# A change to a kernel

A Trainium2 kernel in Tile. Each change is traced through the code before it is run; then its result is given, and at the end why.

## The inputs

From the reference program:

~~~python
D_MODEL = 1024
BATCH = 1
SEQ = 512
DEPTH = 2
ROPE_THETA = 500000.0
EPS = 1e-6
NEG = -1e30
Q_BLOCK = 128
GROUP_WIDTH = D_MODEL // 4
D_MIX = 4 * GROUP_WIDTH
MLA_HEADS = 4
MLA_NOPE = 64
MLA_ROPE = 32
MLA_QK = MLA_NOPE + MLA_ROPE
MLA_V = GROUP_WIDTH // MLA_HEADS
MLA_Q_RANK = 256
MLA_KV_RANK = 128
CONV_WIDTH = 3
SG_CHUNK = 128
SG_GROUPS = 4
SG_GDIM = GROUP_WIDTH // SG_GROUPS
MOBA_HEADS = 4
MOBA_HD = GROUP_WIDTH // MOBA_HEADS
MOBA_ROT = MOBA_HD // 4
MOBA_BLOCK = 256
MOBA_TOPK = 3
SPLIT_SIZES = (
    MLA_Q_RANK, MLA_KV_RANK, MLA_ROPE, GROUP_WIDTH,
    GROUP_WIDTH, GROUP_WIDTH, GROUP_WIDTH, GROUP_WIDTH,
    GROUP_WIDTH, GROUP_WIDTH, GROUP_WIDTH,
    GROUP_WIDTH, GROUP_WIDTH, GROUP_WIDTH, GROUP_WIDTH,
)
D_IN = 3488
kernel_name = "hybrid_parallel_mla_conv_sgmlp_moba"
_drawn_inputs = setup_inputs
def setup_inputs(seed: int = 0) -> dict:
    key = jax.random.key(seed)
    ks = jax.random.split(key, 24)
    L, D, GW = DEPTH, D_MODEL, GROUP_WIDTH
    f32 = jnp.float32
    def nrm(k, shape, scale):
        return jax.random.normal(k, shape, f32) * scale
    def gain(k, shape):
        return 1.0 + 0.05 * jax.random.normal(k, shape, f32)
    x = jax.random.normal(ks[0], (BATCH, SEQ, D), f32)
    offset = jax.random.randint(ks[1], (BATCH, 1), 0, 4096, dtype=jnp.int32)
    positions = (offset + jnp.arange(SEQ, dtype=jnp.int32)[None, :]).astype(jnp.int32)
    return {
        "x": x,
        "positions": positions,
        "norm_g": gain(ks[2], (L, D)),
        "w_in": nrm(ks[3], (L, D, D_IN), D ** -0.5),
        "mla_q_norm_g": gain(ks[4], (L, MLA_Q_RANK)),
        "mla_w_uq": nrm(ks[5], (L, MLA_Q_RANK, MLA_HEADS * MLA_QK), MLA_Q_RANK ** -0.5),
        "mla_kv_norm_g": gain(ks[6], (L, MLA_KV_RANK)),
        "mla_w_ukv": nrm(ks[7], (L, MLA_KV_RANK, MLA_HEADS * (MLA_NOPE + MLA_V)), MLA_KV_RANK ** -0.5),
        "mla_q_g": gain(ks[8], (L, MLA_QK)),
        "mla_k_nope_g": gain(ks[9], (L, MLA_NOPE)),
        "mla_k_rope_g": gain(ks[10], (L, MLA_ROPE)),
        "conv_w": nrm(ks[11], (L, CONV_WIDTH, GW), CONV_WIDTH ** -0.5),
        "sg_ln_g": gain(ks[12], (L, GW)),
        "sg_ln_b": nrm(ks[13], (L, GW), 0.02),
        "sg_w": nrm(ks[14], (L, SG_GROUPS, SG_CHUNK, SG_CHUNK), SG_CHUNK ** -0.5),
        "sg_b": 1.0 + nrm(ks[15], (L, SG_GROUPS, SG_CHUNK), 0.1),
        "moba_q_g": gain(ks[16], (L, MOBA_HD)),
        "moba_k_g": gain(ks[17], (L, MOBA_HD)),
        "w_out": nrm(ks[18], (L, D_MIX, D), D_MIX ** -0.5),
    }
def setup_inputs(seed=0):
    import zlib
    import numpy as np
    out = dict(_drawn_inputs(seed))
    spreads = {}
    factors = {'mla_q_norm_g': 8.0,
     'mla_kv_norm_g': 8.0,
     'mla_q_g': 8.0,
     'mla_k_nope_g': 8.0,
     'mla_k_rope_g': 8.0,
     'sg_ln_g': 4.139,
     'sg_ln_b': 8.0,
     'moba_q_g': 8.0,
     'moba_k_g': 8.0}
    for name, (base, spread) in spreads.items():
        noise = np.random.default_rng([zlib.crc32(name.encode()), seed]).standard_normal(out[name].shape)
        drawn = base * np.exp(spread * noise) if base else spread * noise
        out[name] = __import__('jax').numpy.asarray(drawn.astype(out[name].dtype))
    for name, factor in factors.items():
        out[name] = (out[name] * factor).astype(out[name].dtype)
    return out
~~~

## The kernel

This version passes the check below. Parts that the changes do not touch are left out, as marked.

~~~python
from contextlib import ExitStack
import heapq
import math
import concourse.bass as bass
import concourse.tile as tile
from concourse import mybir
from concourse.masks import make_identity
from concourse._compat import with_exitstack
F32 = mybir.dt.float32
F32R = mybir.dt.float32r
I32 = mybir.dt.int32
AF = mybir.ActivationFunctionType
ALU = mybir.AluOpType
AX = mybir.AxisListType
P = 128
S = 512
NT = S // P
D = 1024
KT = D // P
DEPTH = 2
D_IN = 3488
GW = 256
EPS = 1e-6
BIG = 1e30
THETA = 500000.0
TWO_PI = 6.283185307179586
NRAW, NW, NT2 = 2, 6, 9
WSLACK = 0.0
AHEAD = 4
NWARM, NWARM2 = 3, 1
ROPET, MIXT = 7000.0, 23000.0
ROPEB, ROPEV = 400.0, 200.0
EARLY = ('sq0', 'sq1', 'sq2')
YORDER, YCUT = (2, 3, 0, 1, 4, 6, 5, 7), 6
WORDER = (1, 0, 2, 3)
TAIL = ((0, 256), (256, 512))
C_CQ, C_KV, C_GA, C_CH, C_CB, C_CC, C_GB = 0, 256, 416, 672, 928, 1184, 1440
C_SU, C_SV, C_GC, C_MQ, C_MK, C_MV, C_GD = 1696, 1952, 2208, 2464, 2720, 2976, 3232
def dram(ap, offset, pattern):
    return bass.AP(tensor=ap.tensor, offset=ap.offset + offset, ap=pattern)
def split_const(v, bits):
    e = math.floor(math.log2(abs(v))) + 1
    q = 2.0 ** (e - bits)
    a = round(v / q) * q
    return a, v - a
class Event:
    def __init__(self):
        self.t, self.waiters = None, []
class Order:
    def __init__(self):
        self.now = 0.0
        self.clk = {"A": 0.0, "V": 0.0, "G": 0.0, "D": 0.0}
        self.heap, self.seq = [], 0
        self.slots = {}
    def spawn(self, gen, due=None, prio=0):
        heapq.heappush(self.heap, (self.now if due is None else due, prio, self.seq, gen))
        self.seq += 1
    def set(self, ev, t):
        ev.t = t
        for prio, gen in ev.waiters:
            self.spawn(gen, self.now, prio)
        ev.waiters = []
    def resume(self, prio, gen):
        try:
            w = next(gen)
        except StopIteration:
            return
        if isinstance(w, Event):
            if w.t is None:
                w.waiters.append((prio, gen))
            else:
                self.spawn(gen, self.now, prio)
        else:
            self.spawn(gen, w, prio)
    def run(self):
        while self.heap:
            due = [x for x in self.heap if x[0] <= self.now]
            if not due:
                self.now = self.heap[0][0]
                continue
            x = min(due, key=lambda y: (y[1], y[0], y[2]))
            self.heap.remove(x)
            heapq.heapify(self.heap)
            self.resume(x[1], x[3])
class Slots:
    def __init__(self, order, n, make):
        self.o, self.make, self.free = order, make, [0.0] * n
        self.ev = []
    def get(self, ch, *a):
        if self.free:
            self.free.sort()
            t = self.free.pop(0)
        else:
            e = Event()
            self.ev.append(e)
            yield e
            t = e.slot
        ch.t = max(ch.t, t)
        return self.make(*a)
    def put(self, ch):
        if self.ev:
            e = self.ev.pop(0)
            e.slot = ch.t
            self.o.set(e, self.o.now)
        else:
            self.free.append(ch.t)
LAT, PELAT, SLACK, PEMARGIN = 130.0, 220.0, 300.0, 80.0
def free_size(ap):
    n = 1
    for d in ap.shape[1:]:
        n *= d
    return n
class Chain:
    def __init__(self, o, t=None):
        self.o = o
        self.t = o.now if t is None else t
        self.pe_t = None
    def _emit(self, e, cost, f, a, k):
        while self.t > self.o.now + SLACK:
            yield self.t - SLACK
        self.o.clk[e] = max(self.o.clk[e], self.t, self.o.now) + cost
        self.t = self.o.clk[e] + LAT
        f(*a, **k)
    def act(self, f, *a, **k):
        extra = sum(1 for x in ("accum_out", "scale", "bias") if x in k and not isinstance(k[x], float))
        return self._emit("A", 93 + 0.834 * free_size(a[1]) + 93 * extra, f, a, k)
    def dve(self, f, *a, **k):
        src = k["in0"] if "in0" in k else a[1]
        ptr = 61 if "scalar" in k and not isinstance(k["scalar"], float) else 0
        return self._emit("V", 68 + ptr + 1.047 * free_size(src), f, a, k)
    def dve_fast(self, f, *a, **k):
        return self._emit("V", 130 + 0.525 * free_size(a[0]), f, a, k)
    def pool(self, f, *a, **k):
        return self._emit("G", 160 + 2.1 * free_size(a[0]), f, a, k)
    def pow(self, f, *a, **k):
        return self._emit("G", 300 + 165 * free_size(a[0]), f, a, k)
    def pe(self, cost, f, *a, **k):
        if self.t != self.pe_t:
            while self.t + PEMARGIN > self.o.now:
                yield self.t + PEMARGIN
        self.o.now += cost
        self.t = self.pe_t = self.o.now + PELAT
        f(*a, **k)
    def wait(self, ev):
        while ev.t is None:
            yield ev
        self.t = max(self.t, ev.t)
def cost(n):
    return max(n / 2.4, 107.0) + 2.0
@with_exitstack
def hybrid_trunk(ctx: ExitStack, tc: tile.TileContext, x, positions, norm_g, w_c, w_f, w_t, w_o, mla_q_norm_g,
# ... lines 152 to 154 left out
    V, A, G, PE = nc.vector, nc.scalar, nc.gpsimd, nc.tensor
    cst = ctx.enter_context(tc.tile_pool(name="cst", bufs=1))
    lay = ctx.enter_context(tc.tile_pool(name="lay", bufs=1))
    big = ctx.enter_context(tc.tile_pool(name="big", bufs=1))
    rawp = ctx.enter_context(tc.tile_pool(name="rawp", bufs=NRAW))
    wsp = ctx.enter_context(tc.tile_pool(name="wsp", bufs=NW))
    t2p = ctx.enter_context(tc.tile_pool(name="t2p", bufs=NT2))
    wk = ctx.enter_context(tc.tile_pool(name="wk", bufs=1))
    v4p = ctx.enter_context(tc.tile_pool(name="v4p", bufs=4))
    tkp = ctx.enter_context(tc.tile_pool(name="tkp", bufs=2))
    pp = ctx.enter_context(tc.tile_pool(name="pp", bufs=1))
    sm = ctx.enter_context(tc.tile_pool(name="sm", bufs=6))
    ps = ctx.enter_context(tc.tile_pool(name="ps", bufs=1, space=bass.MemoryType.PSUM))
    dr = ctx.enter_context(tc.tile_pool(name="dr", bufs=1, space=bass.MemoryType.DRAM))
    ctx.enter_context(tc.manual_schedule())
    o = Order()
    def psum_slots(tag, n):
        return Slots(o, n, lambda name: ps.tile([P, S], F32, tag=tag, bufs=n, name=name))
    accS, trS, sS = psum_slots("acc", 3), psum_slots("tr", 2), psum_slots("s", 3)
    t2S = Slots(o, NT2, lambda name, dt=F32: t2p.tile([P, S], dt, tag="t2", name=name))
    v4S = Slots(o, 4, lambda name, shape, dt: v4p.tile(shape, dt, tag="v4", name=name))
    ydS = Slots(o, 2, lambda name, shape, dt: big.tile(shape, dt, tag="yd", bufs=2, name=name))
    tkS = Slots(o, 2, lambda name, d: tkp.tile([P, NT, 4, d], F32, tag="tk", name=name))
    hS = Slots(o, 2, lambda name: wk.tile([P, D], F32, tag="h", bufs=2, name=name))
    yaS = Slots(o, 1, lambda name: wk.tile([P, S], F32, tag="ya", name=name))
    obS = Slots(o, 1, lambda name: wk.tile([P, S], F32, tag="ob", name=name))
    zzS = Slots(o, 1, lambda name: wk.tile([P, S + 2], F32, tag="zz", name=name))
    vnS = Slots(o, 1, lambda name: wk.tile([P, GW], F32, tag="vn", name=name))
    rbS = Slots(o, 1, lambda name: wk.tile([P, 2, 64], F32, tag="rb", name=name))
    def p_slots(tag, n, dt):
        return Slots(o, 1, lambda name: pp.tile([P, n], dt, tag=tag, name=name))
# ... lines 186 to 188 left out
    rawS = Slots(o, NRAW, lambda name: rawp.tile([P, 1024], F32, tag="raw", name=f"raw_{name}"))
    wS = Slots(o, NW, lambda name: (wsp.tile([P, 1024], F32R, tag="whi", name=f"whi_{name}"),
                                    wsp.tile([P, 1024], F32R, tag="wlo", name=f"wlo_{name}")))
    def split2(ch, hi, lo, src):
        yield from ch.act(A.activation, hi, src, AF.Copy)
        yield from ch.dve(V.tensor_tensor, lo, src, hi.bitcast(F32), op=ALU.subtract)
    def mm3(ch, n, dst, sh, sl, mh, ml, first, last):
        c = cost(n)
        yield from ch.pe(c, PE.matmul, dst, sh, mh, start=first, stop=False)
        yield from ch.pe(c, PE.matmul, dst, sh, ml, start=False, stop=False)
        yield from ch.pe(c, PE.matmul, dst, sl, mh, start=False, stop=last)
    def dma(ch, nbytes, dst, src):
        o.clk["D"] = max(o.clk["D"], ch.t) + nbytes / 360.0
        nc.sync.dma_start(dst, src)
        ch.t = o.clk["D"] + 2000.0
    x1d = dr.tile([S, D], F32, name="x1d")
    class Unit:
        def __init__(self, src, a, b, name):
            self.src, self.a, self.b, self.name = src, a, b, name
            self.loaded, self.ready, self.wanted = Event(), Event(), False
            self.slots = eS if name[:-2] in EARLY else wS
        def view(self):
            n = self.a * self.b
            return (self.hi[:, :n].rearrange("p (a b) -> p a b", a=self.a),
                    self.lo[:, :n].rearrange("p (a b) -> p a b", a=self.a))
    units, order = {}, []
    early = []
    def early_make(name):
        i = early.pop(0)
        return tuple(y[:, 2 * i:2 * i + 2, :].rearrange("p k n -> p (k n)") for y in (yTh, yTl))
    eS = Slots(o, 0, early_make)
    def early_put(ch):
        early[:] = [0, 1, 2]
        for _ in range(3):
            eS.put(ch)
    def add_unit(*a):
        u = Unit(*a)
        units[u.name] = u
        u.idx = len(order)
        order.append(u)
    FEATS = ["ga0", "ga1", "ch0", "ch1", "cb0", "cb1", "cc0", "cc1", "gb0", "gb1", "su0", "su1",
             "gc0", "gc1", "gd0", "gd1"]
    TOKS = {"sq": ("sv", "mq"), "kv": ("mk", "mv")}
    SEQ = ["sq", "ga0", "ga1", "kv", "su0", "gc0", "ch0", "cc0", "gd0", "gd1",
# ... lines 233 to 283 left out
    def unit(ch, name):
        u = units[name]
        for v in order[u.idx:u.idx + AHEAD]:
            v.wanted = True
        yield from ch.wait(u.ready)
        return u.view()
    LOAD_HOOKS = {}
    def shared(slots, n):
        left = [n]
        def put(ch):
            left[0] -= 1
            if left[0] == 0:
                slots.put(ch)
        return put
    nhalf = cst.tile([P, 16], F32, name="nhalf")
    G.memset(nhalf, -0.5)
    ident = cst.tile([P, P], F32, name="ident")
    make_identity(nc, ident)
    maskb = cst.tile([P, S], F32, name="maskb")
    cosT = cst.tile([P, NT, 16], F32, name="cosT")
    sinT = cst.tile([P, NT, 16], F32, name="sinT")
    hTh = big.tile([P, KT, S], F32R, name="hTh")
    hTl = big.tile([P, KT, S], F32R, name="hTl")
    yTh = big.tile([P, KT - 2, S], F32R, name="yTh")
    yTl = big.tile([P, KT - 2, S], F32R, name="yTl")
    G.memset(maskb, 0.0)
    G.affine_select(out=maskb[:, 384:512], in_=maskb[:, 384:512], pattern=[[-1, P]], base=0,
                    channel_multiplier=1, compare_op=ALU.is_ge, fill=BIG)
    junk = cst.tile([P, GW], F32, name="junk")
    posi = cst.tile([P, NT], I32, name="posi")
    posf = cst.tile([P, NT], F32, name="posf")
    inv = cst.tile([P, 16], F32, name="inv")
# ... lines 316 to 320 left out
        ch = Chain(o)
        sc = yield from t2S.get(ch, "rope_scratch")
        def carve(i):
            return sc[:, i * 64:(i + 1) * 64].rearrange("p (t i) -> p t i", t=NT)
# ... lines 325 to 327 left out
        def free_engine():
            while True:
                if ch.t > o.now + SLACK:
                    yield ch.t - SLACK
                if o.clk["V"] <= o.now + ROPEV:
                    return True
                if o.clk["G"] <= o.now + SLACK:
                    return False
                yield o.now + 60.0
        def dv(f, *a, **k):
            if (yield from free_engine()):
                yield from ch.dve(getattr(V, f), *a, **k)
            else:
                yield from ch.pool(getattr(G, f), *a, **k)
        def stt(out, in0, c, in1, op0, op1):
            if (yield from free_engine()):
                yield from ch.dve(V.scalar_tensor_tensor, out, in0=in0, scalar=c, in1=in1, op0=op0, op1=op1)
            else:
                yield from ch.pool(G.tensor_scalar, tmp, in0, c, None, op0=op0)
                yield from dv("tensor_tensor", out, tmp, in1, op=op1)
# ... lines 348 to 378 left out
    def bcast(src, offset, n, name):
        tl = lay.tile([P, n], F32, tag=name, name=name)
        nc.sync.dma_start(tl, dram(src, offset, [[0, P], [1, n]]))
        return tl
    class Layer:
        pass
    def load_norm_gain(L):
        ch = Chain(o)
        L.ng = []
        for c in (0, 512):
            g = yield from t2S.get(ch, f"ng{c}_{L.l}")
            dma(ch, P * 2048, g, dram(norm_g, L.l * D + c, [[0, P], [1, 512]]))
            L.ng.append(g)
        o.set(L.ng_ev, ch.t)
    def load_params(L):
        l = L.l
        L.cg = lay.tile([P, 384], F32, tag="cg_b", name="cg_b")
        nc.sync.dma_start(L.cg[:, 0:256], dram(mla_q_norm_g, l * 256, [[0, P], [1, 256]]))
        nc.sync.dma_start(L.cg[:, 256:384], dram(mla_kv_norm_g, l * 128, [[0, P], [1, 128]]))
        L.gq = bcast(mla_q_g, l * 96, 96, "gq_b")
        L.gk = bcast(mla_k_nope_g, l * 64, 64, "gk_b")
        L.gr = bcast(mla_k_rope_g, l * 32, 32, "gr_b")
        L.lg = bcast(sg_ln_g, l * GW, GW, "lg_b")
        L.lb = bcast(sg_ln_b, l * GW, GW, "lb_b")
        L.dq = bcast(moba_q_g, l * 64, 64, "dq_b")
        L.dk = bcast(moba_k_g, l * 64, 64, "dk_b")
        L.sgb = lay.tile([P, 4], F32, tag="sgb", name="sgb")
        nc.sync.dma_start(L.sgb, dram(sg_b, l * 512, [[1, P], [P, 4]]))
        L.cw = lay.tile([P, 2, 3], F32, tag="cw", name="cw")
        for j in range(3):
            nc.sync.dma_start(L.cw[:, :, j], dram(conv_w, (l * 3 + j) * GW, [[1, P], [P, 2]]))
        L.par_t = o.now + 4000.0
        L.ssq = lay.tile([P, NT, 3], F32, tag="ssq", name="ssq")
        L.krt = lay.tile([P, NT, 32], F32, tag="krt", name="krt")
        def scale():
            ch = Chain(o, L.par_t)
            yield from ch.pool(G.tensor_scalar, L.gq, L.gq, -(96 ** -0.5), None, op0=ALU.mult)
            yield from ch.pool(G.tensor_scalar, L.dq, L.dq, -0.125, None, op0=ALU.mult)
        o.spawn(scale(), None if L.l else MIXT, 2)
    layers = []
    for l in range(DEPTH):
        L = Layer()
        L.l = l
        L.ng_ev = Event()
        L.hT = [[Event(), Event()] for _ in range(NT)]
        L.xss = [cst.tile([P, 4], F32, name=f"xss{t}_{l}") for t in range(NT)]
        L.qd = [Event() for _ in range(NT)]
        L.kd = [Event() for _ in range(NT)]
        L.stat = [Event() for _ in range(NT)]
        L.Vt, L.Mt, L.gates, L.gate_ev, L.MD = {}, {}, {}, {}, {}
        L.md_ev = {n: [Event() for _ in range(NT)] for n in ("mq", "mk", "mv")}
        L.vt_ev = [Event() for _ in range(NT)]
        L.y = [Event() for _ in range(KT)]
        L.xr = [Event() for _ in range(NT)]
        L.vn_ev = [Event() for _ in range(NT)]
        L.u, L.u_ev, L.b, L.b_ev = {}, {}, {}, {}
        L.mix_ev, L.mla_ev, L.QK_ev = Event(), Event(), Event()
        L.x = [None] * NT
        for n in ("ga0", "ga1", "gd0", "gd1"):
            L.gate_ev[n] = Event()
        for j in range(2):
            L.u_ev[j] = Event()
            L.b_ev[j] = [Event() for _ in range(3)]
        layers.append(L)
    def pow_rstd(ch, dst, src, n):
        return ch.pow(G.tensor_tensor, dst, src, nhalf[:, :n], op=ALU.pow)
    def square_half(ch, L, t, c, junk, xx):
        yield from ch.act(A.activation, junk, xx[:, c * 512:(c + 1) * 512], AF.Square, scale=D ** -0.5,
                          accum_out=L.xss[t][:, c:c + 1])
    def pre_norm(L, t, xx, t0, release):
        ch = Chain(o, t0)
        s1 = L.xss[t]
        yield from ch.pool(G.tensor_scalar, s1[:, 2:3], s1[:, 0:1], s1[:, 1:2], EPS, op0=ALU.add, op1=ALU.add)
        yield from pow_rstd(ch, s1[:, 3:4], s1[:, 2:3], 1)
        yield from ch.wait(L.ng_ev)
        h = yield from hS.get(ch, f"h{t}_{L.l}")
# ... lines 455 to 462 left out
        if t == NT - 1:
            for _ in range(2):
                (t2S if L.l else sS).put(ch)
        def half(c):
            c2 = Chain(o, tps[c])
            tp = yield from trS.get(c2, f"hT{t}_{c}_{L.l}")
            for k in range(4):
                kt = c * 4 + k
                yield from c2.pe(109.0, PE.transpose, tp[:, k * P:(k + 1) * P], h[:, kt * P:(kt + 1) * P], ident)
            hput(c2)
            yield from split2(c2, hTh[:, c * 4:c * 4 + 4, t * P:(t + 1) * P],
                              hTl[:, c * 4:c * 4 + 4, t * P:(t + 1) * P], tp.rearrange("p (k n) -> p k n", k=4))
            trS.put(c2)
            o.set(L.hT[t][c], c2.t)
        for c in range(2):
            o.spawn(half(c))
    def rope(ch, x1, x2, cb, sb, nh, nd, name):
        tab = yield from rbS.get(ch, f"rb{name}")
        n = nh * nd
        ta = tab[:, 0, :n].rearrange("p (h d) -> p h d", h=nh)
        tb = tab[:, 1, :n].rearrange("p (h d) -> p h d", h=nh)
        on_dve = o.clk["V"] + ROPEB < max(o.clk["G"], ch.t)
        for out_, in0, in1, op in ((ta, x2, sb, ALU.mult), (tb, x1, sb, ALU.mult), (x1, x1, cb, ALU.mult),
                                   (x2, x2, cb, ALU.mult), (x1, x1, ta, ALU.subtract), (x2, x2, tb, ALU.add)):
            if on_dve:
                yield from ch.dve(V.tensor_tensor, out_, in0, in1, op=op)
            else:
                yield from ch.pool(G.tensor_tensor, out_, in0, in1, op=op)
        rbS.put(ch)
    def low_stats(L, t, a, t0, done):
        ch = Chain(o, t0)
        ssq, krt = L.ssq, L.krt
        ct = L.ct[t]
        for i, (c0, c1) in enumerate(((384, 416), (256, 384), (0, 256))):
            yield from ch.act(A.activation, junk[:, :c1 - c0], a[:, c0:c1], AF.Square,
                              accum_out=ssq[:, t, 2 - i:3 - i])
        yield from ch.act(A.activation, krt[:, t, :], a[:, 384:416], AF.Copy)
        done(ch)
        m = sm.tile([P, 8], F32, tag="ms", name=f"ms{t}_{L.l}")
        yield from ch.dve(V.tensor_scalar, m[:, 0:1], ssq[:, t, 1:2], 1.0 / 128, EPS, op0=ALU.mult, op1=ALU.add)
        yield from ch.dve(V.tensor_scalar, m[:, 1:2], ssq[:, t, 2:3], 1.0 / 32, EPS, op0=ALU.mult, op1=ALU.add)
        yield from ch.dve(V.tensor_scalar, m[:, 2:3], ssq[:, t, 0:1], EPS / 256, EPS * EPS, op0=ALU.mult,
                          op1=ALU.add)
        yield from ch.dve(V.tensor_scalar, m[:, 3:4], ssq[:, t, 1:2], EPS / 128, EPS * EPS, op0=ALU.mult,
                          op1=ALU.add)
        yield from pow_rstd(ch, m[:, 4:6], m[:, 0:2], 2)
        L.ms[t] = m
        o.set(L.stat[t], ch.t)
        yield from ch.dve(V.scalar_tensor_tensor, krt[:, t, :], in0=krt[:, t, :], scalar=m[:, 5:6], in1=L.gr,
                          op0=ALU.mult, op1=ALU.mult)
        L.kr_left -= 1
# ... lines 514 to 516 left out
        yield from rope(ch, krt[:, :, 0:16], krt[:, :, 16:32], cosT, sinT, 4, 16, f"k{L.l}")
        yield from ch.wait(L.QK_ev)
        yield from ch.pool(G.tensor_copy, L.K[:, :, :, 64:96], krt.unsqueeze(2).to_broadcast([P, NT, 4, 32]))
        o.set(L.kr_ev, ch.t)
    def low_chain(L, t, a, t0):
        ch = Chain(o, max(t0, L.par_t))
        l = L.l
        done = shared(accS, 2)
        ct = yield from t2S.get(ch, f"ct{t}_{l}")
        L.ct[t] = ct
        o.spawn(low_stats(L, t, a, t0, done))
# ... lines 528 to 530 left out
        for k in range(3):
            yield from ch.pe(109.0, PE.transpose, tp[:, k * P:(k + 1) * P], ct[:, k * P:(k + 1) * P], ident)
        t2S.put(ch)
        c_h = yield from t2S.get(ch, f"cTh{t}_{l}", F32R)
        c_l = yield from t2S.get(ch, f"cTl{t}_{l}", F32R)
        yield from split2(ch, c_h[:, :384], c_l[:, :384], tp[:, :384])
        trS.put(ch)
# ... lines 538 to 545 left out
        yield from mm3(ch, 512, kv_ps, c_h[:, 256:384], c_l[:, 256:384], uk_h[:, 0, :], uk_l[:, 0, :], True, True)
        t2S.put(ch)
        t2S.put(ch)
        L.up_left -= 1
        if L.up_left == 0:
# ... lines 551 to 553 left out
    def q_chain(L, t, q_ps, t0):
        ch = Chain(o, t0)
        l = L.l
        if t == 0:
            L.Q = yield from tkS.get(ch, f"Q{l}", 96)
            L.K = yield from tkS.get(ch, f"K{l}", 96)
            o.set(L.QK_ev, ch.t)
        yield from ch.wait(L.QK_ev)
        Q = L.Q
        m = sm.tile([P, 8], F32, tag="m", name=f"mq{t}_{l}")
        qv = q_ps[:, :384].rearrange("p (h d) -> p h d", h=4)
        yield from ch.act(A.activation, Q[:, t], qv, AF.Copy)
        sS.put(ch)
        for h in range(4):
            yield from ch.act(A.activation, junk[:, :96], Q[:, t, h, :], AF.Square, accum_out=m[:, h:h + 1])
        yield from ch.wait(L.stat[t])
        ms = L.ms[t]
        yield from ch.dve(V.tensor_scalar, m[:, 0:4], m[:, 0:4], 1.0 / 96, ms[:, 2:3], op0=ALU.mult, op1=ALU.add)
        yield from pow_rstd(ch, m[:, 4:8], m[:, 0:4], 4)
        for h in range(4):
            yield from ch.dve(V.scalar_tensor_tensor, Q[:, t, h, :], in0=Q[:, t, h, :], scalar=m[:, 4 + h:5 + h],
                              in1=L.gq, op0=ALU.mult, op1=ALU.mult)
        yield from ch.wait(rope_ev)
        cb = cosT[:, t, :].unsqueeze(1).to_broadcast([P, 4, 16])
        sb = sinT[:, t, :].unsqueeze(1).to_broadcast([P, 4, 16])
        yield from rope(ch, Q[:, t, :, 64:80], Q[:, t, :, 80:96], cb, sb, 4, 16, f"q{t}{l}")
        o.set(L.qd[t], ch.t)
    def kv_chain(L, t, kv_ps, t0):
        ch = Chain(o, t0)
        l = L.l
        yield from ch.wait(L.QK_ev)
        K = L.K
        if t % 2 == 0:
            L.Vt[t // 2] = yield from v4S.get(ch, f"Vt{t}_{l}", [P, 2, 4, P], F32R)
            o.set(L.vt_ev[t // 2], ch.t)
        kv4 = kv_ps.rearrange("p (h d) -> p h d", h=4)
        m = sm.tile([P, 8], F32, tag="mk", name=f"mk{t}_{l}")
        yield from ch.act(A.activation, K[:, t, :, 0:64], kv4[:, :, 0:64], AF.Copy)
        tk = ch.t
        yield from ch.wait(L.stat[t])
        yield from ch.wait(L.vt_ev[t // 2])
        ms = L.ms[t]
        vt = L.Vt[t // 2][:, t % 2]
        v_in = kv4[:, :, 64:128]
        yield from ch.act(A.activation, vt[:, :, 0:64], v_in, AF.Copy, scale=ms[:, 4:5])
        yield from ch.dve(V.scalar_tensor_tensor, vt[:, :, 64:128], in0=v_in, scalar=ms[:, 4:5],
                          in1=vt[:, :, 0:64].bitcast(F32), op0=ALU.mult, op1=ALU.subtract)
        sS.put(ch)
        tv = ch.t
        ch = Chain(o, max(tk, L.stat[t].t))
        for h in range(4):
            yield from ch.act(A.activation, junk[:, :64], K[:, t, h, 0:64], AF.Square, accum_out=m[:, h:h + 1])
        yield from ch.dve(V.tensor_scalar, m[:, 0:4], m[:, 0:4], 1.0 / 64, ms[:, 3:4], op0=ALU.mult, op1=ALU.add)
        yield from pow_rstd(ch, m[:, 4:8], m[:, 0:4], 4)
        for h in range(4):
            yield from ch.dve(V.scalar_tensor_tensor, K[:, t, h, 0:64], in0=K[:, t, h, 0:64],
                              scalar=m[:, 4 + h:5 + h], in1=L.gk, op0=ALU.mult, op1=ALU.mult)
        o.set(L.kd[t], max(ch.t, tv))
    def sv_chain(L, t, a, t0, put):
        ch = Chain(o, t0)
        l = L.l
        if t == 0:
            L.vn = [(yield from v4S.get(ch, f"vnh{l}", [P, NT, GW], F32R)),
                    (yield from v4S.get(ch, f"vnl{l}", [P, NT, GW], F32R))]
            o.set(L.vn_alloc, ch.t)
        yield from ch.wait(L.vn_alloc)
        st = sm.tile([P, 6], F32, tag="bst", name=f"bst{t}_{l}")
        mv = sm.tile([P, 3], F32, tag="bmv", name=f"bmv{t}_{l}")
        yield from ch._emit("V", 340, V.bn_stats, (), dict(out=st, in_=a[:, 0:256]))
        yield from ch._emit("V", 80, V.bn_aggr, (), dict(out=mv[:, 0:2], in_=st))
        yield from ch.pool(G.tensor_scalar, mv[:, 1:2], mv[:, 1:2], 1.0, EPS, op0=ALU.mult, op1=ALU.add)
        yield from pow_rstd(ch, mv[:, 2:3], mv[:, 1:2], 1)
        v = yield from vnS.get(ch, f"vn{t}_{l}")
        yield from ch.dve(V.scalar_tensor_tensor, v, in0=a[:, 0:256], scalar=mv[:, 0:1], in1=L.lg,
                          op0=ALU.subtract, op1=ALU.mult)
        put(ch)
        yield from ch.dve(V.scalar_tensor_tensor, v, in0=v, scalar=mv[:, 2:3], in1=L.lb,
                          op0=ALU.mult, op1=ALU.add)
        yield from split2(ch, L.vn[0][:, t, :], L.vn[1][:, t, :], v)
        vnS.put(ch)
        o.set(L.vn_ev[t], ch.t)
    def mix_chain(L):
        ch = Chain(o)
# ... lines 637 to 640 left out
        yield from ch._emit("G", 600, G.affine_select, (),
                            dict(out=sgw, in_=sgw, pattern=[[0, 4], [1, P]], base=0, channel_multiplier=-1,
                                 compare_op=ALU.is_ge, fill=0.0))
        wsh = yield from t2S.get(ch, f"wsh{l}", F32R)
        wsl = yield from t2S.get(ch, f"wsl{l}", F32R)
        yield from split2(ch, wsh, wsl, sgw.rearrange("p g s -> p (g s)"))
        obS.put(ch)
        for t in range(NT):
            yield from ch.wait(L.vn_ev[t])
        L.mix = (yield from hS.get(ch, f"mix{l}")).rearrange("p (n g d) -> p n g d", n=NT, g=4)
# ... lines 651 to 666 left out
    def gate(ch, a, name):
        th = yield from t2S.get(ch, f"th_{name}")
        yield from ch.act(A.activation, th, a, AF.Tanh, scale=0.5)
        yield from ch.dve(V.scalar_tensor_tensor, th, in0=th, scalar=1.0, in1=a, op0=ALU.add, op1=ALU.mult)
        accS.put(ch)
        return th
    def y_tiles(L, kt):
        hi, lo = (yTh, yTl) if kt < 6 else L.yD
        return hi[:, kt % 6, :], lo[:, kt % 6, :]
    def put_y(ch, L, kt, yv):
        if kt == 6:
            L.yD = []
            for i in range(2):
                L.yD.append((yield from ydS.get(ch, f"yD{i}_{L.l}", [P, 2, S], F32R)))
        yield from split2(ch, *y_tiles(L, kt), yv)
        o.set(L.y[kt], ch.t)
    def su_chain(j):
        def f(L, a, t0):
# ... lines 685 to 687 left out
            accS.put(ch)
            yield from ch.wait(L.mix_ev)
            mt = yield from trS.get(ch, f"mixT{j}_{L.l}")
            for t in range(NT):
# ... lines 692 to 700 left out
    def finish(ch, L, kt, yv, tg):
        yield from ch.dve(V.scalar_tensor_tensor, yv, in0=yv, scalar=0.5, in1=tg, op0=ALU.mult, op1=ALU.mult)
        t2S.put(ch)
        yield from put_y(ch, L, kt, yv)
    def gc_chain(j):
        def f(L, a, t0):
            ch = Chain(o, t0)
            tg = yield from gate(ch, a, f"gc{j}_{L.l}")
            yield from ch.wait(L.u_ev[j])
            yield from finish(ch, L, 4 + j, L.u[j], tg)
            t2S.put(ch)
        return f
    def ch_chain(j):
        def f(L, a, t0):
            ch = Chain(o, t0)
            L.b[j] = yield from t2S.get(ch, f"chs{j}_{L.l}")
            yield from ch.act(A.activation, L.b[j], a, AF.Copy)
            accS.put(ch)
            o.set(L.b_ev[j][0], ch.t)
        return f
    def cc_chain(j):
        def f(L, a, t0):
# ... lines 723 to 730 left out
            for i in (1, 2):
                yield from ch.dve(V.scalar_tensor_tensor, c, in0=zz[:, i:S + i], scalar=L.cw[:, j, i:i + 1],
                                  in1=c, op0=ALU.mult, op1=ALU.add)
            zzS.put(ch)
            o.set(L.b_ev[j][1], ch.t)
        return f
    def cb_chain(j):
        def f(L, a, t0):
            ch = Chain(o, t0)
            yield from ch.wait(L.b_ev[j][1])
            yield from ch.dve(V.tensor_tensor, L.b[j], a, L.b[j], op=ALU.mult)
            accS.put(ch)
            o.set(L.b_ev[j][2], ch.t)
        return f
    def gb_chain(j):
        def f(L, a, t0):
            ch = Chain(o, t0)
            tg = yield from gate(ch, a, f"gb{j}_{L.l}")
            yield from ch.wait(L.b_ev[j][2])
            yield from finish(ch, L, 2 + j, L.b[j], tg)
            t2S.put(ch)
        return f
    def g_chain(name):
        def f(L, a, t0):
            ch = Chain(o, t0)
            L.gates[name] = yield from gate(ch, a, f"{name}_{L.l}")
            o.set(L.gate_ev[name], ch.t)
        return f
    def mqk_chain(nm):
        def f(L, t, a, t0, put):
            ch = Chain(o, t0)
            l = L.l
            gn = L.dq if nm == "mq" else L.dk
            if t == 0:
                L.MD[nm] = yield from ydS.get(ch, f"{nm}{l}", [P, NT, 4, 64], F32)
                o.set(L.md_alloc[nm], ch.t)
            yield from ch.wait(L.md_alloc[nm])
            dst = L.MD[nm]
            a4 = a[:, 0:256].rearrange("p (h d) -> p h d", h=4)
            m = sm.tile([P, 8], F32, tag="m" if nm == "mq" else "mk", name=f"m{nm}{t}_{l}")
            yield from ch.act(A.activation, dst[:, t], a4, AF.Copy)
            put(ch)
            for h in range(4):
                yield from ch.act(A.activation, junk[:, :64], dst[:, t, h, :], AF.Square, accum_out=m[:, h:h + 1])
            yield from ch.pool(G.tensor_scalar, m[:, 0:4], m[:, 0:4], 1.0 / 64, EPS, op0=ALU.mult, op1=ALU.add)
            yield from pow_rstd(ch, m[:, 4:8], m[:, 0:4], 4)
            for h in range(4):
                yield from ch.dve(V.scalar_tensor_tensor, dst[:, t, h, :], in0=dst[:, t, h, :],
                                  scalar=m[:, 4 + h:5 + h], in1=gn, op0=ALU.mult, op1=ALU.mult)
            yield from ch.wait(rope_ev)
            ce = cosT[:, t, :].rearrange("p (i two) -> p i two", two=2)[:, :, 0]
            se = sinT[:, t, :].rearrange("p (i two) -> p i two", two=2)[:, :, 0]
            yield from rope(ch, dst[:, t, :, 0:8], dst[:, t, :, 8:16], ce.unsqueeze(1).to_broadcast([P, 4, 8]),
                            se.unsqueeze(1).to_broadcast([P, 4, 8]), 4, 8, f"{nm}{t}{l}")
            o.set(L.md_ev[nm][t], ch.t)
        return f
    def mv_chain(L, t, a, t0, put):
        ch = Chain(o, t0)
        if t % 2 == 0:
            L.Mt[t // 2] = yield from v4S.get(ch, f"Mt{t}_{L.l}", [P, 2, 4, P], F32R)
            o.set(L.mt_ev[t // 2], ch.t)
        yield from ch.wait(L.mt_ev[t // 2])
        mt = L.Mt[t // 2][:, t % 2]
        yield from split2(ch, mt[:, :, 0:64], mt[:, :, 64:128], a[:, 0:256].rearrange("p (h d) -> p h d", h=4))
        put(ch)
        o.set(L.md_ev["mv"][t], ch.t)
    class Head:
        pass
    def soft_chain(H, qt, s, t0):
        ch = Chain(o, t0)
        n = (qt + 1) * P
        pr = yield from pS[qt].get(ch, f"p{H.name}{qt}")
        mn = sm.tile([P, 4], F32, tag="mn", name=f"mn{H.name}{qt}")
        yield from ch.dve(V.tensor_tensor_reduce, out=pr, in0=s[:, :n], in1=maskb[:, S - n:S], scale=1.0,
                          scalar=BIG, op0=ALU.add, op1=ALU.min, accum_out=mn[:, 0:1])
        sS.put(ch)
        yield from ch.act(A.activation, pr, pr, AF.Exp, scale=-1.0, bias=mn[:, 0:1], accum_out=mn[:, 1:2])
        yield from ch.dve(V.reciprocal, mn[:, 2:3], mn[:, 1:2])
        if o.clk["A"] + 0.4 * n < o.clk["V"]:
            yield from ch.act(A.activation, pr, pr, AF.Copy, scale=mn[:, 2:3])
        else:
            yield from ch.dve_fast(V.tensor_scalar, pr, pr, mn[:, 2:3], None, op0=ALU.mult)
        H.pr[qt] = pr
        o.set(H.soft[qt], ch.t)
    def pt_all(H):
        for kb in range(NT):
            ch = Chain(o)
            yield from pt_block(ch, H, kb)
# ... lines 819 to 831 left out
    def pt_split(ch, H, kb, tp, n):
        ph = yield from phS[kb].get(ch, f"ph{H.name}{kb}")
        pl = yield from plS[kb].get(ch, f"pl{H.name}{kb}")
        yield from split2(ch, ph, pl, tp[:, :n])
        trS.put(ch)
        H.pt[kb] = (ph, pl)
        o.set(H.pt_ev[kb], ch.t)
    def pv_chain(L, H):
        ch = Chain(o)
# ... lines 841 to 873 left out
    def tsplit(ch, parts, tp):
        for hi, lo, src in parts(tp):
            yield from split2(ch, hi, lo, src)
    def heads(L, grp, Vt, prep, qk):
        prev = None
        ya_box, ya_left, ya_ev = None, None, None
        for h in range(4):
            H = Head()
# ... lines 882 to 899 left out
    def mla_heads(L):
# ... lines 901 to 905 left out
        def prep(H):
            H.prep_ev = [Event(), Event()]
            H.op = [None, None]
            def part(i, src):
                ch = Chain(o)
                tp = yield from trS.get(ch, f"t{i}{H.name}")
# ... lines 912 to 921 left out
            def free(ch):
                for _ in range(4):
                    t2S.put(ch)
# ... lines 925 to 929 left out
        def qk(ch, H, qt, s):
            (qh, ql), (kh, kl) = H.op
            n = (qt + 1) * P
            yield from mm3(ch, n, s, qh[:96, qt * P:n], ql[:96, qt * P:n], kh[:96, :n], kl[:96, :n], True, True)
        yield from heads(L, "a", L.Vt, prep, qk)
        o.set(L.mla_ev, o.now)
    def moba_heads(L):
        ch0 = Chain(o)
        for t in range(NT):
            for nm in ("mq", "mk", "mv"):
                yield from ch0.wait(L.md_ev[nm][t])
        yield from ch0.wait(L.mla_ev)
        pair = {}
        def prep(H):
# ... lines 944 to 976 left out
            def free(ch):
                for _ in range(3):
                    t2S.put(ch)
# ... lines 980 to 982 left out
        def qk(ch, H, qt, s):
            n = (qt + 1) * P
            qs, kd, kl = (pair[k, H.h % 2] for k in ("mq", "mk", "kl"))
            yield from ch.pe(cost(n), PE.matmul, s, qs[:, qt * P:n], kd[:, :n], start=True, stop=False)
            yield from ch.pe(cost(n), PE.matmul, s, qs[:, qt * P:n], kl[:, :n], start=False, stop=True)
        yield from heads(L, "d", L.Mt, prep, qk)
    def load_x(L, src, t, name):
        ch = Chain(o)
        L.x[t] = yield from v4S.get(ch, name, [P, D], F32)
        dma(ch, P * D * 4, L.x[t], src[t * P:(t + 1) * P, :])
        o.set(L.xr[t], ch.t)
    def load_residual(L):
        for t in range(NT):
            yield from load_x(L, x[0] if L.l == 0 else x1d, t, f"xr{t}_{L.l}")
    def out_chain(L, half, t, a, t0, c0=0, c1=512):
        ch = Chain(o, t0)
        l = L.l
# ... lines 1000 to 1010 left out
            def release(c):
                c2 = Chain(o, max(c.t, tend))
                v4S.put(c2)
            o.spawn(pre_norm(layers[l + 1], t, L.x[t], ch.t, release))
    def main():
        m = Chain(o)
        def tok(L, n, width, t, dst, us):
            for k in range(KT):
                if n == "c" and k % 4 == 0:
                    yield from m.wait(L.hT[t][k // 4])
                if t == 0 and k % 2 == 0:
                    us.append((yield from unit(m, f"{n}{k // 2}_{L.l}")))
                wh, wlo = us[k // 2]
                yield from mm3(m, width, dst, hTh[:, k, t * P:(t + 1) * P], hTl[:, k, t * P:(t + 1) * P],
                               wh[:, k % 2, :], wlo[:, k % 2, :], k == 0, k == KT - 1)
                if t == NT - 1 and k % 2 == 1:
                    done_unit(f"{n}{k // 2}_{L.l}")
                yield o.now
        def done_unit(name):
            if units[name].slots is not eS:
                units[name].slots.put(m)
        early_put(m)
        for L in layers:
# ... lines 1034 to 1072 left out
            for half in range(2):
                us = {}
                def part(t, a, i0, i1, c0=0, c1=512):
                    for i in range(i0, i1):
                        k = YORDER[i]
# ... lines 1078 to 1120 left out
        for _ in range(NWARM):
# ... lines 1122 to 1132 left out
        def after(t):
            def f():
                o.spawn(load_x(L0, x[0], t, f"x{t}_0"))
            return f
# ... lines 1137 to 1147 left out
            def pre(t):
                ch = Chain(o)
                h = None
                for c in range(2):
                    yield from ch.wait(L0.x0[c] if t == 0 else L0.xr[t])
                    if c == 0:
                        h = yield from sS.get(ch, f"sq{t}")
                    yield from square_half(ch, L0, t, c, h, L0.x[t])
                sS.put(ch)
                yield from pre_norm(L0, t, L0.x[t], ch.t, v4S.put)
# ... lines 1158 to 1161 left out
        for _ in range(NWARM2):
# ... lines 1163 to 1186 left out
_INS = ['x', 'positions', 'norm_g', 'w_c', 'w_f', 'w_t', 'w_o', 'mla_q_norm_g', 'mla_w_uq', 'mla_kv_norm_g',
        'mla_w_ukv', 'mla_q_g', 'mla_k_nope_g', 'mla_k_rope_g', 'conv_w', 'sg_ln_g', 'sg_ln_b', 'sg_w', 'sg_b',
        'moba_q_g', 'moba_k_g']
_OUTS = [((1, 512, 1024), 'float32')]
def kernel(**inputs):
# ... lines 1192 to 1199 left out
    for name in _INS:
        a = _np.ascontiguousarray(inputs[name])
        arrays[f"in_{name}_dram"] = a
        args.append(nc.dram_tensor(f"in_{name}_dram", a.shape, _mybir.dt.from_np(a.dtype), kind="ExternalInput").ap())
    for i, (shape, dtype) in enumerate(_OUTS):
        dt = _mybir.dt.from_np(_np.dtype(dtype))
        args.append(nc.dram_tensor(f"out_{i}_dram", shape, dt, kind="ExternalOutput").ap())
# ... lines 1207 to 1212 left out
~~~

## The check

Each version is built for the chip and then run in the instruction-level simulator with its race detector on. The run must end, and the outputs must be finite and agree with the reference within bounds. A version can fail by a data race, a semaphore race, a deadlock, NaN or inf, wrong values, a read of memory that it has not written, or a refusal by the build. The simulator fills memory that was never written with NaN and refuses most reads of bytes that still belong to an earlier tile. Tile gives a tile its slot at its first write; tiles of one tag take their slots in the order in which the code first writes them, while other ready work may be reordered; a deadlock over slots is found when the kernel is built. The race detector takes semaphore waits and drains, with what follows from them, as order. Queue order serves between TensorE's matmuls and transposes, except in the row-tile case below; on another engine it does not order a compute instruction's write after an earlier compute instruction's read, whatever the distance. It also counts as data races, when nothing orders them, two engines on one PSUM bank and 32-partition quadrant, reads included; two matmuls from different row tiles of one tiling mode into one bank and quadrant; and two Pool instructions in which different Q7 cores both read or both write the same 16 partitions, the cores being counted from each operand's start partition. A wait on an engine's compute instruction covers its earlier compute instructions. Most reads of SBUF or PSUM bytes last written under another tensor's name are refused, padding included.

## Change 1, to the kernel above

~~~diff
--- before.py
+++ after.py
@@ -413,7 +413,10 @@
         def scale():
             ch = Chain(o, L.par_t)
             yield from ch.pool(G.tensor_scalar, L.gq, L.gq, -(96 ** -0.5), None, op0=ALU.mult)
+            yield from ch.pool(G.tensor_tensor, L.gq[:, 0:64], L.gq[:, 0:64], L.gk, op=ALU.mult)
             yield from ch.pool(G.tensor_scalar, L.dq, L.dq, -0.125, None, op0=ALU.mult)
+            yield from ch.pool(G.tensor_tensor, L.dq[:, 16:64], L.dq[:, 16:64], L.dk[:, 16:64], op=ALU.mult)
+            o.set(L.gain_ev, ch.t)
         o.spawn(scale(), None if L.l else MIXT, 2)
     layers = []
     for l in range(DEPTH):
@@ -432,7 +435,7 @@
         L.xr = [Event() for _ in range(NT)]
         L.vn_ev = [Event() for _ in range(NT)]
         L.u, L.u_ev, L.b, L.b_ev = {}, {}, {}, {}
-        L.mix_ev, L.mla_ev, L.QK_ev = Event(), Event(), Event()
+        L.mix_ev, L.mla_ev, L.QK_ev, L.gain_ev = Event(), Event(), Event(), Event()
         L.x = [None] * NT
         for n in ("ga0", "ga1", "gd0", "gd1"):
             L.gate_ev[n] = Event()
@@ -476,6 +479,23 @@
             o.set(L.hT[t][c], c2.t)
         for c in range(2):
             o.spawn(half(c))
+    def head_squares(ch, dst, src, d, name):
+        sq = yield from t2S.get(ch, f"sq{name}")
+        sq = sq[:, :4 * d].rearrange("p (h d) -> p h d", h=4)
+        yield from ch.act(A.activation, sq, src, AF.Square)
+        c2 = Chain(o, ch.t)
+        yield from c2.dve(V.tensor_reduce, dst, sq, AX.X, ALU.add)
+        t2S.put(c2)
+        return c2.t
+    def times(ch, dst, x, y):
+        if o.clk["V"] + ROPEB < max(o.clk["G"], ch.t):
+            yield from ch.dve(V.tensor_tensor, dst, x, y, op=ALU.mult)
+        else:
+            yield from ch.pool(G.tensor_tensor, dst, x, y, op=ALU.mult)
+    def heads_of(row, h=4):
+        return row.unsqueeze(1).to_broadcast([P, h, row.shape[-1]])
+    def per_head(r, d):
+        return r.unsqueeze(2).to_broadcast([P, 4, d])
     def rope(ch, x1, x2, cb, sb, nh, nd, name):
         tab = yield from rbS.get(ch, f"rb{name}")
         n = nh * nd
@@ -494,17 +514,13 @@
         ssq, krt = L.ssq, L.krt
         ct = L.ct[t]
         for i, (c0, c1) in enumerate(((384, 416), (256, 384), (0, 256))):
-            yield from ch.act(A.activation, junk[:, :c1 - c0], a[:, c0:c1], AF.Square,
+            yield from ch.act(A.activation, junk[:, :c1 - c0], a[:, c0:c1], AF.Square, scale=(c1 - c0) ** -0.5,
                               accum_out=ssq[:, t, 2 - i:3 - i])
         yield from ch.act(A.activation, krt[:, t, :], a[:, 384:416], AF.Copy)
         done(ch)
         m = sm.tile([P, 8], F32, tag="ms", name=f"ms{t}_{L.l}")
-        yield from ch.dve(V.tensor_scalar, m[:, 0:1], ssq[:, t, 1:2], 1.0 / 128, EPS, op0=ALU.mult, op1=ALU.add)
-        yield from ch.dve(V.tensor_scalar, m[:, 1:2], ssq[:, t, 2:3], 1.0 / 32, EPS, op0=ALU.mult, op1=ALU.add)
-        yield from ch.dve(V.tensor_scalar, m[:, 2:3], ssq[:, t, 0:1], EPS / 256, EPS * EPS, op0=ALU.mult,
-                          op1=ALU.add)
-        yield from ch.dve(V.tensor_scalar, m[:, 3:4], ssq[:, t, 1:2], EPS / 128, EPS * EPS, op0=ALU.mult,
-                          op1=ALU.add)
+        yield from ch.dve(V.tensor_scalar, m[:, 0:2], ssq[:, t, 1:3], EPS, None, op0=ALU.add)
+        yield from ch.dve(V.tensor_scalar, m[:, 2:4], ssq[:, t, 0:2], EPS, EPS * EPS, op0=ALU.mult, op1=ALU.add)
         yield from pow_rstd(ch, m[:, 4:6], m[:, 0:2], 2)
         L.ms[t] = m
         o.set(L.stat[t], ch.t)
@@ -563,20 +579,23 @@
         m = sm.tile([P, 8], F32, tag="m", name=f"mq{t}_{l}")
         qv = q_ps[:, :384].rearrange("p (h d) -> p h d", h=4)
         yield from ch.act(A.activation, Q[:, t], qv, AF.Copy)
+        tc = ch.t
+        ts = yield from head_squares(ch, m[:, 0:4], qv, 96, f"q{t}{l}")
         sS.put(ch)
-        for h in range(4):
-            yield from ch.act(A.activation, junk[:, :96], Q[:, t, h, :], AF.Square, accum_out=m[:, h:h + 1])
-        yield from ch.wait(L.stat[t])
+        c2 = Chain(o, ts)
+        yield from c2.wait(L.stat[t])
         ms = L.ms[t]
-        yield from ch.dve(V.tensor_scalar, m[:, 0:4], m[:, 0:4], 1.0 / 96, ms[:, 2:3], op0=ALU.mult, op1=ALU.add)
-        yield from pow_rstd(ch, m[:, 4:8], m[:, 0:4], 4)
-        for h in range(4):
-            yield from ch.dve(V.scalar_tensor_tensor, Q[:, t, h, :], in0=Q[:, t, h, :], scalar=m[:, 4 + h:5 + h],
-                              in1=L.gq, op0=ALU.mult, op1=ALU.mult)
+        yield from c2.dve(V.tensor_scalar, m[:, 0:4], m[:, 0:4], 1.0 / 96, ms[:, 2:3], op0=ALU.mult, op1=ALU.add)
+        yield from pow_rstd(c2, m[:, 4:8], m[:, 0:4], 4)
+        ch = Chain(o, tc)
+        yield from ch.wait(L.gain_ev)
+        yield from times(ch, Q[:, t], Q[:, t], heads_of(L.gq))
         yield from ch.wait(rope_ev)
         cb = cosT[:, t, :].unsqueeze(1).to_broadcast([P, 4, 16])
         sb = sinT[:, t, :].unsqueeze(1).to_broadcast([P, 4, 16])
         yield from rope(ch, Q[:, t, :, 64:80], Q[:, t, :, 80:96], cb, sb, 4, 16, f"q{t}{l}")
+        ch.t = max(ch.t, c2.t)
+        yield from ch.dve(V.tensor_tensor, Q[:, t], Q[:, t], per_head(m[:, 4:8], 96), op=ALU.mult)
         o.set(L.qd[t], ch.t)
     def kv_chain(L, t, kv_ps, t0):
         ch = Chain(o, t0)
@@ -589,7 +608,7 @@
         kv4 = kv_ps.rearrange("p (h d) -> p h d", h=4)
         m = sm.tile([P, 8], F32, tag="mk", name=f"mk{t}_{l}")
         yield from ch.act(A.activation, K[:, t, :, 0:64], kv4[:, :, 0:64], AF.Copy)
-        tk = ch.t
+        tk = yield from head_squares(ch, m[:, 0:4], kv4[:, :, 0:64], 64, f"k{t}{l}")
         yield from ch.wait(L.stat[t])
         yield from ch.wait(L.vt_ev[t // 2])
         ms = L.ms[t]
@@ -601,13 +620,9 @@
         sS.put(ch)
         tv = ch.t
         ch = Chain(o, max(tk, L.stat[t].t))
-        for h in range(4):
-            yield from ch.act(A.activation, junk[:, :64], K[:, t, h, 0:64], AF.Square, accum_out=m[:, h:h + 1])
         yield from ch.dve(V.tensor_scalar, m[:, 0:4], m[:, 0:4], 1.0 / 64, ms[:, 3:4], op0=ALU.mult, op1=ALU.add)
         yield from pow_rstd(ch, m[:, 4:8], m[:, 0:4], 4)
-        for h in range(4):
-            yield from ch.dve(V.scalar_tensor_tensor, K[:, t, h, 0:64], in0=K[:, t, h, 0:64],
-                              scalar=m[:, 4 + h:5 + h], in1=L.gk, op0=ALU.mult, op1=ALU.mult)
+        yield from ch.dve(V.tensor_tensor, K[:, t, :, 0:64], K[:, t, :, 0:64], per_head(m[:, 4:8], 64), op=ALU.mult)
         o.set(L.kd[t], max(ch.t, tv))
     def sv_chain(L, t, a, t0, put):
         ch = Chain(o, t0)
@@ -767,21 +782,25 @@
             yield from ch.wait(L.md_alloc[nm])
             dst = L.MD[nm]
             a4 = a[:, 0:256].rearrange("p (h d) -> p h d", h=4)
-            m = sm.tile([P, 8], F32, tag="m" if nm == "mq" else "mk", name=f"m{nm}{t}_{l}")
+            m = sm.tile([P, 8], F32, tag="m2" if nm == "mq" else "mk2", name=f"m{nm}{t}_{l}")
             yield from ch.act(A.activation, dst[:, t], a4, AF.Copy)
+            tc = ch.t
+            ts = yield from head_squares(ch, m[:, 0:4], a4, 64, f"{nm}{t}{l}")
             put(ch)
-            for h in range(4):
-                yield from ch.act(A.activation, junk[:, :64], dst[:, t, h, :], AF.Square, accum_out=m[:, h:h + 1])
-            yield from ch.pool(G.tensor_scalar, m[:, 0:4], m[:, 0:4], 1.0 / 64, EPS, op0=ALU.mult, op1=ALU.add)
-            yield from pow_rstd(ch, m[:, 4:8], m[:, 0:4], 4)
-            for h in range(4):
-                yield from ch.dve(V.scalar_tensor_tensor, dst[:, t, h, :], in0=dst[:, t, h, :],
-                                  scalar=m[:, 4 + h:5 + h], in1=gn, op0=ALU.mult, op1=ALU.mult)
+            c2 = Chain(o, ts)
+            yield from c2.pool(G.tensor_scalar, m[:, 0:4], m[:, 0:4], 1.0 / 64, EPS, op0=ALU.mult, op1=ALU.add)
+            yield from pow_rstd(c2, m[:, 4:8], m[:, 0:4], 4)
+            ch = Chain(o, tc)
+            yield from ch.wait(L.gain_ev)
+            d = 64 if nm == "mq" else 16
+            yield from times(ch, dst[:, t, :, 0:d], dst[:, t, :, 0:d], heads_of(gn[:, 0:d]))
             yield from ch.wait(rope_ev)
             ce = cosT[:, t, :].rearrange("p (i two) -> p i two", two=2)[:, :, 0]
             se = sinT[:, t, :].rearrange("p (i two) -> p i two", two=2)[:, :, 0]
             yield from rope(ch, dst[:, t, :, 0:8], dst[:, t, :, 8:16], ce.unsqueeze(1).to_broadcast([P, 4, 8]),
                             se.unsqueeze(1).to_broadcast([P, 4, 8]), 4, 8, f"{nm}{t}{l}")
+            ch.t = max(ch.t, c2.t)
+            yield from ch.dve(V.tensor_tensor, dst[:, t], dst[:, t], per_head(m[:, 4:8], 64), op=ALU.mult)
             o.set(L.md_ev[nm][t], ch.t)
         return f
     def mv_chain(L, t, a, t0, put):
~~~

### Trace

1. The hunks in the diff's order.
   - `scale()`: two Pool `tensor_tensor` ops fold `L.gk` into `L.gq[:, 0:64]` and `L.dk[:, 16:64]` into `L.dq[:, 16:64]`; `L.gain_ev` is set.
   - Layer setup: `L.gain_ev` is created.
   - New helpers `head_squares` (one `t2` slot), `times`, `heads_of`, `per_head`.
   - `low_stats`: Square scaled by n^-0.5; four `tensor_scalar` become two.
   - `q_chain`: squares from PSUM, gain, rope, then rstd.
   - `kv_chain`: squares from PSUM; the `gk` product goes.
   - `mqk_chain`: the same rework; `sm` tags `m2` and `mk2` are new; `mk` takes gain only on 0:16.

2. `scale()`. Does every reader of a folded gain come after the fold? `q_chain` has `yield from ch.wait(L.gain_ev)` before `times(ch, Q[:, t], ..., heads_of(L.gq))`, and `mqk_chain` has the same wait before its `times`. The wait matters because layer 0 spawns `scale()` only at MIXT = 23000; code emission then follows the fold, and Tile adds the semaphores. `L.gk` and `L.dk` are written by `bcast` DMAs in `load_params` before `scale` is spawned. The event is created in the layer loop beside `L.QK_ev`. Closed.

3. Algebra of the fold. An MLA score is the sum over 96 columns of q·gq·k·g. Columns 0:64 carry no rotation, so gk may sit on q. Columns 64:96 of `gq` keep only the factor -(96^-0.5), and the key side there is `krt` times `L.gr` as before. In MoBA, rope touches 0:8 and 8:16, so columns 16:64 may be folded; `d = 64 if nm == "mq" else 16` gives q all 64 columns and k only 0:16. Column 15 gets dk on the key and not in dq; column 16 gets it in dq and not on the key. No column is doubled or lost. With 512 tokens and blocks of 256 there are two blocks against `MOBA_TOPK = 3`; block selection cannot hinge on separate key gains. Closed by the index ranges.

4. `low_stats`. i=0 covers width 32 into `ssq[:, t, 2:3]`, i=1 width 128 into 1:2, i=2 width 256 into 0:1. Square of x·n^-0.5 summed gives the mean. `m[:, 0:2] = ssq[:, t, 1:3] + EPS` is kv mean plus EPS in column 0 and rope mean plus EPS in column 1, as before. `m[:, 2:4] = ssq[:, t, 0:2]*EPS + EPS*EPS` is q in column 2 and kv in column 3, as before: EPS/256 times the sum equals EPS times the mean. `pow_rstd` fills 4:6; `m[:, 4:5]` and `m[:, 5:6]` keep their meaning. The op with a single scalar and `None` has the form already used in `scale`. Equal values.

5. `head_squares`. For q, `sq[:, :4*96]` is 384 of 512 columns; for the others 256. ACT reads PSUM, writes an SBUF fp32 tile; the Trainium skill's PSUM page lets ScalarE read PSUM in any dtype. DVE reduces [P,4,d] along the free axis to [P,4] into `m[:, 0:4]`, which is the first write of `m`; columns 4:8 are written by the pow before `per_head` reads them. The data are fp32, so low-precision accumulation is not in question. The positional order `AX.X, ALU.add` cannot be checked against printed lines; it remains a small doubt.

6. PSUM banks. `q_chain` reads `q_ps` twice, both on ACT. In `kv_chain` ACT reads for copy, squares and V-hi, and DVE reads `v_in` for V-lo afterwards. Tile orders two engines on one bank of one tensor. `sS.put(ch)` and `put(ch)` come after the Square is emitted, and DVE's reduce touches only SBUF. No conflict.

7. Is the `t2` slot in `head_squares` able to close a cycle? NT2 = 9. The chain now holds an `sS` or `acc` slot while asking for `t2`. Holder side: `low_chain` holds `ct`, returns it, then holds `cTh`, `cTl` while needing `sS` (partly left out). One shape: all three `sS` slots with q0, kv0, q1 while low chains 1, 2, 3 each hold two: 6, plus `rope_scratch` 1, is 7 of 9. Two remain; q0 takes one, emits one ACT and one DVE op, and puts it back without waiting for anything else. Requests are served in order through `self.ev.pop(0)`, so a later gate cannot overtake q0.

8. The same for `mqk_chain`, which holds `acc`. In SEQ, `sq` is first and then `ga0`, `ga1`, `kv`; long holders by then are two gates. MLA heads take four per head and return four in `free`; they use `sS` and `tr`, not `acc` in the printed lines. One head's four plus two gates is 6 of 9, and the heads finish without the mk chain's accumulator and return their slots. `moba_heads` starts only after every `md_ev`. No cycle appears; parts of `main`, `heads` and `prep` are left out, so the count is not full.

9. `sm` lifetimes. `m` and `mk` now carry only q and kv (4 tiles per layer), `m2` and `mk2` mq and mk (4 per layer), with 6 slots each. Within a layer no reuse arises; layer 1's tile t=2 needs layer 0's t=0, whose last read was the final multiply before `qd` or `md_ev`. Growth is two tags of 6 tiles with 32 bytes of data each, small.

10. Order inside `q_chain`. ACT copies into `Q[:, t]`; `c2` emits the statistics; `times` multiplies in place; rope works on 64:96; `ch.t = max(ch.t, c2.t)` and the final multiply by `per_head(m[:, 4:8], 96)`. Rope mixes columns of one head only, so a per-head factor commutes. All of these are emitted in sequence in one generator. `qd` is set after the last one. `mqk_chain` is alike with `md_ev`.

11. `kv_chain`: the nope block is multiplied by rstd alone, and `kd` takes `max(ch.t, tv)`. `head_squares` returns `c2.t` as `tk`, so the statistic is emitted before `tensor_scalar` reads `m[:, 0:4]`. The `K` rope part 64:96 is another column range.

12. Operands and names. `heads_of(L.gq)` is [P,1,96] broadcast to [P,4,96]; `per_head` is [P,4,1] broadcast to [P,4,d]. All are SBUF at partition 0, so Pool's ban on PSUM and the VectorE quadrant warning are not met. The local `tc = ch.t` hides the context only inside functions that do not use it. Tile names `sqq00`, `sqmq00`, `sqk00`, `sqmk00` differ.

13. Layer 1 reuses the one-slot `lay` tags. Layer 0's last reads of `gq`, `gk`, `dq`, `dk` lie in `scale`, q and mqk chains; the call site of layer 1's `load_params` is left out. The last reader of `gk` moves earlier, into `scale`. No late reader is added.

14. Weighing. No certain fault was found. The riskiest new access is the `t2` slot taken while `sS` or `acc` is held; it closes on `t2S.put(c2)` right after the reduce, with the in-order queue. Remaining doubts are the unseen slot traffic and the reduce's argument order. The forecast is a pass.

Verdict before the run: it passes the check (chance of passing: 80 in 100).

### Result

The version passed the check.

## Why change 1 passed

A near version deadlocked:

~~~text
DeadlockException: Deadlock detected!
Tile mmq2_0_856 (needed by I-871, InstTensorReduce from kernel.py::123) is waiting for a slot of tag 'm' of pool 'sm' (bufs=6); all of that tag's slots are held by mmq0_0_732, mmq1_0_798, mq0_0_412, mq1_0_526, mq2_0_648, mq3_0_704.
Tile raw_kv3_0_931 (needed by I-932, InstDMACopy from kernel.py::202) is waiting for a slot of tag 'raw' of pool 'rawp' (bufs=2); all of that tag's slots are held by raw_kv1_0_782, raw_kv2_0_834.
If the tiles on a line above must be live at the same time, raise bufs= for their tag or give some of them another tag.
  line 1226, in kernel: with _tile.TileContext(nc) as tc:
~~~

From that version to this one:

~~~diff
--- before.py
+++ after.py
@@ -783,5 +783,5 @@
             dst = L.MD[nm]
             a4 = a[:, 0:256].rearrange("p (h d) -> p h d", h=4)
-            m = sm.tile([P, 8], F32, tag="m" if nm == "mq" else "mk", name=f"m{nm}{t}_{l}")
+            m = sm.tile([P, 8], F32, tag="m2" if nm == "mq" else "mk2", name=f"m{nm}{t}_{l}")
             yield from ch.act(A.activation, dst[:, t], a4, AF.Copy)
             tc = ch.t
~~~

The easiest place to break was the lifetime of the small statistics tile `m`, not its size. Before the change, `m` in `q_chain` and `mqk_chain` was last read by the `scalar_tensor_tensor` loop, ahead of `rope_ev`. After it, the rstd there in `m[:, 4:8]` is read only by the last multiply, `per_head(m[:, 4:8], ...)`, which is emitted after the waits on `gain_ev` and `rope_ev` and after the rope.

In the near version mq shared tag `m` with q. The message names the six holders: `mq0_0` to `mq3_0`, `mmq0_0` and `mmq1_0`. The seventh tile, `mmq2_0`, was wanted by an `InstTensorReduce`, the reduce in `head_squares`. Likely the multiplies that would free the slots were emitted behind that reduce on the Vector engine, so it waited for work behind itself. The `raw_kv3_0` line is likely a consequence.

The line that keeps it right is `tag="m2" if nm == "mq" else "mk2"`. Each tag then holds four tiles per layer in `bufs=6`, so no slot is reused within a layer. A slot first comes back at layer 1's t=2, after layer 0's t=0. The deciding rule is in the message: all slots of a tag held, so the next first write cannot start.

On a chip. No chip run of this version is shown, and a pass in the simulator leaves that open.

The trace in hindsight. The forecast was right. Step 9 decided it: four tiles per layer in six slots, with reuse first at layer 1's t=2. It did not say why the split is needed, that `m` now lives past `gain_ev` and `rope_ev`.

Step 9 is false for `mk` in "the final multiply before qd or md_ev": kv's last read precedes `kd`. Step 14 is false in "The riskiest new access is the `t2` slot": the near version's run broke on tag `m`.

Step 7's "Two remain" rested on a partial sum: it leaves out the two `t2` slots that `mix_chain` takes for `wsh` and `wsl`. Steps 7, 8 and 13 leaned on left-out lines. The pass settles the reduce's argument order and the `t2` doubt for this build.

To carry over. When a change moves the last read of a small rotating tile behind more waits, count how many tiles of its tag are live together against `bufs`, and check whether the read that frees a slot is emitted behind the write that needs it.
